# A change to a kernel

A Trainium2 kernel in Tile. Each change is traced through the code before it is run; then its result is given, and at the end why.

## The inputs

From the reference program:

~~~python
D_MODEL = 2048
BATCH = 1
SEQ = 256
DEPTH = 1
GRID_W = 64
D_MIX = D_MODEL
NH_A = 4
DH_A = D_MIX // 2 // NH_A
W_A = NH_A * DH_A
NH_B = 8
DH_B = (D_MIX - W_A) // NH_B
W_B = NH_B * DH_B
CHUNK = 64
WIN_ROWS_MAX = 8
WIN_COLS = 16
D_FF = ((8 * D_MODEL // 3 + 255) // 256) * 256
CONV_W = 3
N_MOD = 6
N_GATES = 4 * NH_A
IN_SIZES = (W_A, W_A, W_A, W_A, N_GATES, W_B, W_B, W_B)
IN_COLS = sum(IN_SIZES)
IN_SPLITS = tuple(int(s) for s in np.cumsum(IN_SIZES)[:-1])
EPS = 1e-6
HEAD_DIM = 64
A_Q_HEADS = 16
A_KV_HEADS = 4
A_GROUP = A_Q_HEADS // A_KV_HEADS
WINDOW = 128
B_HEADS = 16
BLOCK = 128
D_FF_2 = ((8 * D_MODEL // 3 + 255) // 256) * 256
A_Q_W = A_Q_HEADS * HEAD_DIM
A_KV_W = A_KV_HEADS * HEAD_DIM
B_W = B_HEADS * HEAD_DIM
IN_SPLITS_2 = (A_Q_W, A_KV_W, A_KV_W, B_W, B_W, B_W, D_MODEL, D_MODEL)
IN_WIDTH = sum(IN_SPLITS_2)
IN_OFFSETS = tuple(int(o) for o in np.cumsum(IN_SPLITS_2)[:-1])
_drawn_inputs = setup_inputs
def setup_inputs(seed=0):
    out = dict(first_inputs(seed))
    for name, value in second_inputs(seed + 1).items():
        if name != "x":
            out[name + "_2"] = value
    return out
def setup_inputs(seed=0):
    import zlib
    import numpy as np
    out = dict(_drawn_inputs(seed))
    spreads = {}
    factors = {'g_norm1': 7.778,
     'g_head_a': 8.0,
     'rpb': 8.0,
     'g_norm2': 7.418,
     'conv_b': 8.0,
     'norm_mix_g_2': 5.243,
     'sink_logits_2': 20.412,
     'norm_ffn_g_2': 4.088,
     'norm_final_g_2': 7.626}
    for name, (base, spread) in spreads.items():
        noise = np.random.default_rng([zlib.crc32(name.encode()), seed]).standard_normal(out[name].shape)
        drawn = base * np.exp(spread * noise) if base else spread * noise
        out[name] = __import__('jax').numpy.asarray(drawn.astype(out[name].dtype))
    for name, factor in factors.items():
        out[name] = (out[name] * factor).astype(out[name].dtype)
    return out
~~~

## The kernel

This version passes the check below. Parts that the changes do not touch are left out, as marked.

~~~python
from contextlib import ExitStack
import concourse.bass as bass
import concourse.tile as tile
from concourse import mybir
from concourse._compat import with_exitstack
F32 = mybir.dt.float32
F32R = mybir.dt.float32r
AF = mybir.ActivationFunctionType
ALU = mybir.AluOpType
PSUM = bass.MemoryType.PSUM
P = 128
T = 256
D = 2048
KD = 16
FF = 5632
NFF = 44
# ... lines 17 to 25 stand in the diff
for _n, _w in VEC:
    VOFF[_n] = _o
    _o += _w
# ... lines 29 to 34 stand in the diff
        self.pool = pool
        self.free_list = list(range(n))
        self.n = n
        self.low = n
        self.k = 0
    def get(self, name, dt=F32, shape=(P, 512)):
        assert self.free_list, "arena is full"
        i = self.free_list.pop(0)
        self.low = min(self.low, len(self.free_list))
        self.k += 1
        t = self.pool.tile(list(shape), dt, tag=f"a{i}", bufs=1, name=f"{name}_{self.k}")
        return Slot(i, t)
    def put(self, *slots):
        for s in slots:
            assert s.live
            s.live = False
            self.free_list.append(s.i)
class Slot:
    def __init__(self, i, t):
        self.i, self.t, self.live = i, t, True
    def __getitem__(self, k):
# ... lines 56 to 101 stand in the diff
    const = ctx.enter_context(tc.tile_pool(name="const", bufs=1))
    wpool = ctx.enter_context(tc.tile_pool(name="wpool", bufs=1))
    apool = ctx.enter_context(tc.tile_pool(name="apool", bufs=1))
    mpool = ctx.enter_context(tc.tile_pool(name="mpool", bufs=1))
# ... lines 106 to 119 stand in the diff
    acc = const.tile([P, T], F32, tag="acc", name="acc")
    accy = const.tile([P, T], F32, tag="accy", name="accy")
    gp = [const.tile([P, T + 2], F32, tag=f"gp{i}", name=f"gp{i}") for i in range(2)]
    def vc(name, i=0):
        o = VOFF[name] + i
        return vec[:, o:o + 1]
    ident = cst[:, C_ID:C_ID + P]
# ... lines 127 to 135 stand in the diff
    def tmp():
        return small("tmp", T, 8)
    def mm(out, lhsT, rhs, start, stop_):
        PE.matmul(out, lhsT, rhs, start=start, stop=stop_, skip_group_check=True)
    def split_pair(src, pair):
        S.copy(pair[:, 0:T], src)
        V.tensor_sub(pair[:, T:2 * T], src, pair[:, 0:T].bitcast(F32))
    def rstd(src, out, n, w=T):
        t = tmp()[:, :w]
        b = tmp()[:, :w]
        V.tensor_scalar(t, src, 1.0 / n, EPS, ALU.mult, ALU.add)
        S.preload_act_table_set("natural_log_exp_and_others")
        S.activation(b, t, AF.Ln)
        S.activation(out, b, AF.Exp, scale=-0.5)
        V.tensor_mul(b, out, out)
# ... lines 151 to 285 stand in the diff
                mm(o, ah, lo, False, False)
                mm(o, al, hi, False, i == n - 1)
        return ps
    side = []
    def run_side(n=1):
        for _ in range(n):
            if side:
                for f in side.pop(0):
                    f()
    def pipeline(units, names):
        out = []
        for k in range(len(units) + names - 1):
            step = []
            for s in range(names - 1, -1, -1):
                if 0 <= k - s < len(units):
                    step.append(units[k - s][s])
            out.append(step[::-1])
        return out
# ... lines 304 to 321 stand in the diff
        names = ("gi", "gf", "F", "M", "e", "g")
        rows["slots"] = [ar.get("rows") for _ in range(3)]
        for j, n in enumerate(names):
            rows[n] = rows["slots"][j // 2][:, (j % 2) * T:(j % 2) * T + T]
        gi, gf, e, F, g, M = (rows[n][0:R] for n in ("gi", "gf", "e", "F", "g", "M"))
        V.tensor_scalar(gi, ps[0:R, 0:T], vec[0:R, VOFF["bi"]:VOFF["bi"] + 1], None, ALU.add)
        V.tensor_copy(gf, ps[64:64 + R, 0:T])
        V.tensor_scalar(gf, gf, vec[0:R, VOFF["bf"]:VOFF["bf"] + 1], None, ALU.add)
        V.scalar_tensor_tensor(e, gf, -1.0, gf, ALU.mult, ALU.min)
        S.preload_act_table_set("natural_log_exp_and_others")
        S.activation(e, e, AF.Exp)
        S.activation(e, e, AF.Ln, bias=1.0)
        V.scalar_tensor_tensor(gf, gf, 0.0, e, ALU.min, ALU.subtract)
        V.memset(F, 0.0)
        V.memset(M, 0.0)
        o4 = ones[0:4, :]
        V.tensor_tensor_scan(F[0:4, :], o4, gf[0:4, :], 0.0, ALU.mult, ALU.add)
        V.tensor_tensor_scan(F[32:36, ::-1], ones[32:36, :], gf[32:36, ::-1], 0.0, ALU.mult, ALU.add)
        V.tensor_sub(g, gi, F)
        V.tensor_tensor_scan(M[0:4, :], o4, g[0:4, :], -3e38, ALU.mult, ALU.max)
        V.tensor_tensor_scan(M[32:36, ::-1], ones[32:36, :], g[32:36, ::-1], -3e38, ALU.mult, ALU.max)
        V.tensor_add(e, F, M)
        S.activation(e, e, AF.Exp, scale=-1.0)
        V.tensor_scalar_mul(M, M, -1.0)
    def gate_cols():
        ps = bank("t")
        for tt in range(2):
            for j, n in enumerate(("M", "e")):
                o = (j * 2 + tt) * R
                PE.transpose(ps[:, o:o + R], rows[n][0:R, tt * P:(tt + 1) * P], ident[0:R, 0:R])
        rows["cols"] = small("gcols", 4 * R, 1)
        V.tensor_copy(rows["cols"], ps[:, 0:4 * R])
        ar.put(rows["slots"][0], rows["slots"][1])
    hn = {}
    def mlstm(h):
# ... lines 357 to 402 left out
        def stage_b():
            pT = bank("s")
            for tt in range(2):
                for sb in range(2):
                    PE.transpose(pT[:, sb * T + tt * P:sb * T + (tt + 1) * P],
                                 s["A"][:, tt * T + sb * P:tt * T + (sb + 1) * P], ident)
            AT = ar.get("AT")
            S.copy(AT[:], pT)
            ar.put(s["A"])
            s["AT"] = AT
        def stage_c():
            po = bank("s")
            for d in range(2):
                for sb in range(2):
                    mm(po[:, d * T:(d + 1) * T], va[h][:, sb * T + d * P:sb * T + (d + 1) * P],
                       s["AT"][:, sb * T:(sb + 1) * T], sb == 0, sb == 1)
            ar.put(s["AT"], va[h])
            ht, sq = ar.get("ht"), ar.get("sq")
            V.tensor_copy(ht[:], po)
            S.activation(sq[:], po, AF.Square)
            s["ht"], s["sq"] = ht, sq
        def stage_d():
            pq = bank("t")
            for d in range(2):
                mm(pq[:, 0:T], ones[:, 0:P], s["sq"][:, d * T:(d + 1) * T], d == 0, d == 1)
            ar.put(s["sq"])
            r = tmp()
            rstd(pq[:, 0:T], r, 256)
            ht = s["ht"]
            for d in range(2):
                V.tensor_mul(ht[:, d * T:(d + 1) * T], ht[:, d * T:(d + 1) * T], r)
# ... lines 434 to 440 stand in the diff
            Tb = ar.get("T")
            r = A["rpb"]
            for rq in range(4):
                src = bass.AP(tensor=r.tensor, offset=r.offset + (h * 15 + 4 + rq) * 127,
                              ap=[[1, 64], [127, 4], [1, 64]])
                p0 = (rq % 2) * 64
                SY.dma_start(Tb[p0:p0 + 64, (rq // 2) * T:(rq // 2 + 1) * T].rearrange("p (a b) -> p a b", a=4), src)
            for qt in range(2):
# ... lines 449 to 454 stand in the diff
                mm(ps[:, qt * T:(qt + 1) * T], qs[:, hh * T + qt * P:hh * T + (qt + 1) * P],
                   ks[:, hh * T:(hh + 1) * T], True, True)
            mx = small("na_m", 2)
            sm = small("na_s", 2)
            for qt in range(2):
                c = slice(qt * T, (qt + 1) * T)
                V.tensor_tensor_reduce(Pm[:, c], s["T"][:, c], ps[:, c], 1.0, -3e38, ALU.add, ALU.max, mx[:, qt:qt + 1])
            ar.put(s["T"])
            V.tensor_scalar_mul(mx, mx, -1.0)
            for qt in range(2):
                c = slice(qt * T, (qt + 1) * T)
                S.activation(Pm[:, c], Pm[:, c], AF.Exp, bias=mx[:, qt:qt + 1], accum_out=sm[:, qt:qt + 1])
            V.reciprocal(sm, sm)
            for qt in range(2):
                c = slice(qt * T, (qt + 1) * T)
                V.tensor_scalar_mul(Pm[:, c], Pm[:, c], sm[:, qt:qt + 1])
            s["P"] = Pm
        def stage_b():
            pT = bank("s")
            for qt in range(2):
                for sb in range(2):
                    PE.transpose(pT[:, sb * T + qt * P:sb * T + (qt + 1) * P],
                                 s["P"][:, qt * T + sb * P:qt * T + (sb + 1) * P], ident)
            PT = ar.get("PT")
            S.copy(PT[:], pT)
# ... lines 480 to 537 stand in the diff
        if j % 2 == 0:
# ... lines 539 to 546 stand in the diff
        for d in range(2):
            c = slice(d * T, (d + 1) * T)
            V.scalar_tensor_tensor(o[:, c], hn[h][:, c], vc("ghead", h * 2 + d), o[:, c], ALU.mult, ALU.mult)
            m = ar.get("mix", F32R)
            split_pair(o[:, c], m)
            mix[8 + h * 2 + d] = m
        ar.put(o, hn[h])
    xs = []
    for b in range(8):
        x = ar.get("x1")
        SY.dma_start(x[:], A["xT"][b])
        xs.append(x)
    def xb(b):
        return xs[b // 2][:, (b % 2) * T:(b % 2) * T + T]
    def sq_acc(src, dst, first):
        if first:
            S.activation(dst, src, AF.Square)
        else:
            t = tmp()
            S.activation(t, src, AF.Square)
            G.tensor_tensor(dst, dst, t, ALU.add)
# ... lines 568 to 580 stand in the diff
    hs = []
    for b in range(16):
# ... lines 583 to 589 stand in the diff
    ffs = []
    for half in range(2):
        ffs = []
        for i in range(HFF):
            n = half * HFF + i
            g_ = gp[i % 2]
            pg = fm(16, hs)
            S.copy(g_[:, 1:T + 1], pg)
            t = tmp()
            def w(j):
                return vc("cw", j * NFF + n)
            V.tensor_scalar_mul(t, g_[:, 0:T], w(0))
            V.scalar_tensor_tensor(t, pg, w(1), t, ALU.mult, ALU.add)
            V.scalar_tensor_tensor(t, g_[:, 2:T + 2], w(2), t, ALU.mult, ALU.add)
            S.activation(t, t, AF.Gelu, bias=vc("cb", n))
            pu = fm(16, hs)
            V.tensor_mul(t, pu, t)
# ... lines 607 to 620 stand in the diff
                V.tensor_scalar_mul(yt, xb(b), vc("gf", b))
                sq_acc(yt, accy, b == 0)
                z = ar.get("y", F32R)
                S.activation(z[:, 0:T], yt, AF.Copy, scale=vc("gmix", b))
                V.scalar_tensor_tensor(z[:, T:2 * T], yt, vc("gmix", b), z[:, 0:T].bitcast(F32), ALU.mult, ALU.subtract)
                y.append(z)
        ar.put(*ffs)
    inv2 = small("inv2", T, 1)
    ps = bank("t")
    mm(ps[:, 0:T], ones[:, 0:P], acc, True, True)
    mm(ps[:, T:2 * T], ones[:, 0:P], accy, True, True)
    rstd(ps[:, 0:T], inv2, D)
    v2 = tmp()
    V.tensor_mul(v2, inv2, inv2)
    V.tensor_mul(v2, ps[:, T:2 * T], v2)
    rstd(v2, inv, D)
    V.tensor_mul(inv, inv, inv2)
    V.tensor_scalar_mul(inv8, inv, 0.125)
    pc = bank("t")
    for tt in range(2):
        mm(pc[:, tt:tt + 1], acc[:, tt * P:(tt + 1) * P], ones[:, 0:1], True, True)
        mm(pc[:, 2 + tt:3 + tt], accy[:, tt * P:(tt + 1) * P], ones[:, 0:1], True, True)
    rstd(pc[:, 0:2], invc[:, 0:2], D, 2)
    vcol = small("vcol", 2, 1)
    V.tensor_mul(vcol, invc[:, 0:2], invc[:, 0:2])
    V.tensor_mul(vcol, pc[:, 2:4], vcol)
    rstd(vcol, invc[:, 2:4], D, 2)
    V.tensor_mul(invc[:, 0:2], invc[:, 0:2], invc[:, 2:4])
    def put_v(ps, v):
        for tt in range(2):
# ... lines 651 to 654 left out
        ps = fm(16, y)
# ... lines 656 to 658 left out
        ps = fm(16, y)
        V.tensor_mul(k2[:, b * T:(b + 1) * T], ps, inv)
    v2s = ar.get("v2")
    ps = tm(16, y)
# ... lines 663 to 782 left out
    for g in range(4):
        qs, ks, vs = ar.get("qb2"), ar.get("kb2"), ar.get("vb2")
# ... lines 785 to 792 left out
        ps = tm(16, y)
# ... lines 794 to 808 left out
        V.scalar_tensor_tensor(xb(b), xb(b), vc("gf", b), inv2, ALU.mult, ALU.mult)
# ... lines 810 to 812 left out
        ps = bank("m")
# ... lines 814 to 826 left out
        ps = fm(16, mg)
# ... lines 828 to 834 left out
    ps = bank("t")
    mm(ps[:, 0:T], ones[:, 0:P], acc, True, True)
    rstd(ps[:, 0:T], inv, D)
    for half in range(2):
        ffs = []
        for i in range(HFF):
            pg = fm(16, z)
            t = tmp()
            V.tensor_mul(t, pg, inv)
            S.activation(t, t, AF.Silu)
            pu = fm(16, z)
            u = tmp()
            V.tensor_mul(u, pu, inv)
            V.tensor_mul(t, t, u)
            f = ar.get("ff", F32R)
            split_pair(t, f)
            ffs.append(f)
        if half == 1:
            ar.put(*z)
        for b in range(16):
            ps = fm(HFF, ffs)
            V.tensor_add(xb(b), ps, xb(b))
            if half == 1:
                sq_acc(xb(b), acc, b == 0)
                V.tensor_scalar_mul(xb(b), xb(b), vc("gfin", b))
        ar.put(*ffs)
    ps = bank("t")
    mm(ps[:, 0:T], ones[:, 0:P], acc, True, True)
    rstd(ps[:, 0:T], inv, D)
    for b in range(16):
# ... lines 865 to 870 stand in the diff
    i = {k: np.asarray(v) for k, v in inputs.items()}
    cat = np.concatenate
    def chunks(tiles):
        n = tiles.shape[0]
        assert n % CT == 0
        return np.ascontiguousarray(tiles.reshape(n // CT, CT, P, P).transpose(0, 2, 1, 3)).reshape(n // CT, P, CT * P)
    def blocks(w):
        k, c = w.shape
        return w.reshape(k // P, P, c // P, P).transpose(2, 0, 1, 3).reshape(-1, P, P)
    def pairs(w):
        k, c = w.shape
        return w.reshape(k // P, P, c // 256, 2, P).transpose(2, 0, 3, 1, 4).reshape(-1, P, P)
    def glu(w, half):
        a = w.reshape(KD, P, 2, 2, HFF, P)[:, :, :, half]
        return a.transpose(3, 2, 0, 1, 4).reshape(-1, P, P)
    def col(v):
        return v.reshape(-1, P).T
    o = {}
    w = i["w_in"][0]
# ... lines 890 to 906 stand in the diff
    wu = cat([wu[:, FF:], wu[:, :FF]], 1)
    wd = i["w_down"][0]
    vu, vd = i["w_ffn_in_2"][0], i["w_ffn_down_2"][0]
    for h in range(2):
        o[f"w_up{h}"] = chunks(glu(wu, h))
        o[f"w_dn{h}"] = chunks(blocks(wd[h * HFF * P:(h + 1) * HFF * P]))
        o[f"v_up{h}"] = chunks(glu(vu, h))
        o[f"v_dn{h}"] = chunks(blocks(vd[h * HFF * P:(h + 1) * HFF * P]))
# ... lines 915 to 918 left out
    vq = cat([vq[:, h * 64:(h + 1) * 64] for pr in SWA_HEADS for h in pr], 1)
    t = [blocks(vq), blocks(vk), pairs(vv)]
    for g in range(4):
        c = slice(g * 256, (g + 1) * 256)
        t += [blocks(vqb[:, c]), blocks(vkb[:, c]), pairs(vvb[:, c])]
    t.append(np.stack([blocks(vga).reshape(16, KD, P, P), blocks(vgb).reshape(16, KD, P, P)], 1).reshape(-1, P, P))
    o["v_in"] = chunks(cat(t))
    ba, bb = i["w_branch_a_2"][0], i["w_branch_b_2"][0]
# ... lines 927 to 942 stand in the diff
    put("g2", col(i["g_norm2"][0]))
    put("cw", cat([col(i["conv_w"][0][j]) for j in range(3)], 1))
    put("cb", col(i["conv_b"][0]))
    put("gf", col(i["g_final"]))
    put("gmix", col(i["norm_mix_g_2"][0]))
    put("gffn", col(i["norm_ffn_g_2"][0]))
    put("gfin", col(i["norm_final_g_2"]))
    bg = i["b_gates"][0]
    for n, name, at in ((0, "bi", 0), (1, "bf", 0), (2, "bi", 32), (3, "bf", 32)):
        vec[at:at + 4, VOFF[name]] = bg[n * 4:n * 4 + 4]
    o["vec"] = vec
    rp = np.zeros((8, 15, 127), np.float32)
    rp[:, :, 48:79] = i["rpb"][0]
    o["rpb"] = rp
    o["sink"] = np.ascontiguousarray(i["sink_logits_2"][0].reshape(1, 16))
    cst = np.zeros((P, NCST), np.float32)
    a = np.arange(P)
    cst[:, C_ID:C_ID + P] = a[:, None] == a[None]
    cst[:, C_TRI:C_TRI + P] = np.where(a[:, None] >= a[None], -1.0, 0.0)
    q, k = 63 - a % 64, np.arange(T) % 64
    lo = np.clip(q - 8, 0, 48)[:, None]
    cst[:, C_NA:C_NA + T] = np.where((k[None] >= lo) & (k[None] < lo + 16), 0.0, NEG)
    d0 = a[:, None] - a[None]
    d1 = 128 + a[:, None] - np.arange(T)[None]
    cst[:, C_DIST:C_DIST + P] = np.where(d0 >= 0, d0, -NEG)
# ... lines 968 to 974 stand in the diff
    from concourse.bass_utils import run_bass_kernel_spmd
    arrays = layout(inputs)
    nc = bacc.Bacc("TRN2", target_bir_lowering=False, num_devices=1)
    aps = {n: nc.dram_tensor(f"in_{n}", a.shape, F32, kind="ExternalInput").ap() for n, a in arrays.items()}
    aps["out"] = nc.dram_tensor("out_0", (8, P, 512), F32, kind="ExternalOutput").ap()
    with tile.TileContext(nc) as tc:
        two_blocks_kernel(tc, aps)
    r = run_bass_kernel_spmd(nc, [{f"in_{n}": a for n, a in arrays.items()}], core_ids=[0])
    got = np.asarray(r.results[0]["out_0"]).reshape(8, P, 2, T).transpose(0, 2, 1, 3).reshape(D, T)
    return np.ascontiguousarray(got.T).reshape(1, T, D)
~~~

## The check

Each version is built for the chip and then run in the instruction-level simulator with its race detector on. The run must end, and the outputs must be finite and agree with the reference within bounds. A version can fail by a data race, a semaphore race, a deadlock, NaN or inf, wrong values, a read of memory that it has not written, or a refusal by the build. The simulator fills memory that was never written with NaN and refuses most reads of bytes that still belong to an earlier tile. Tile gives a tile its slot at its first write; tiles of one tag take their slots in the order in which the code first writes them, while other ready work may be reordered; a deadlock over slots is found when the kernel is built.

## Change 1, to the kernel above

~~~diff
--- before.py
+++ after.py
@@ -17,9 +17,8 @@
 HFF = 22
 EPS = 1e-6
 CT = 8
-NB0 = 14
 NEG = -1e30
-VEC = [("c", 16), ("b_ada", 96), ("g1", 16), ("ghead", 8), ("g2", 16), ("cw", 132), ("cb", 44), ("gf", 16),
+VEC = [("b_ada", 96), ("g1", 16), ("ghead", 8), ("g2", 16), ("cw", 132), ("cb", 44), ("gf", 16),
        ("gmix", 16), ("gffn", 16), ("gfin", 16), ("bi", 1), ("bf", 1)]
 VOFF = {}
 _o = 0
@@ -29,6 +28,35 @@
 NVEC = _o
 C_ID, C_TRI, C_NA, C_DIST = 0, 128, 256, 512
 NCST = 512 + 384
+ADA_COLS = [c for k in range(16) for c in (16 + k, k)] + [n * 16 + k for n in (2, 4, 3, 5) for k in range(16)]
+NBA = 12
+NBJ = 19
+RATE = 2.2
+WA = (0, 1, 2, 3)
+WB = ()
+WREST = ()
+GROUPS = [4, 4, 4, 4]
+JOBS = ([("g", 0)] + [("ka", j) for j in range(NBA - 8, 8)] + [("va", j) for j in range(4)]
+        + [x for p in range(4) for x in (("qb", 2 * p), ("qb", 2 * p + 1), ("kb", 2 * p), ("kb", 2 * p + 1), ("vb", p))])
+OA = [("oa", j) for j in range(8)]
+def w_in_order():
+    at = {"g": 16, "ka": 8, "va": 17, "qb": 25, "kb": 33, "vb": 41, "oa": 49}
+    def job(kind, j, k0, k1):
+        if kind in ("va", "vb"):
+            return [(k, at[kind] + 2 * j + c) for k in range(k0, k1) for c in range(2)]
+        return [(k, at[kind] + j) for k in range(k0, k1)]
+    order, whole, k0 = [], [], 0
+    def put(tiles, w):
+        order.extend(tiles)
+        whole.extend([w] * len(tiles))
+    for gi, g in enumerate(GROUPS):
+        put([(k, b) for k in range(k0, k0 + g) for b in range(NBA)], gi in WA)
+        for kind, j in JOBS[:NBJ]:
+            put(job(kind, j, k0, k0 + g), gi in WB)
+        k0 += g
+    for n, (kind, j) in enumerate(JOBS[NBJ:] + OA):
+        put(job(kind, j, 0, KD), n in WREST)
+    return order, {c for c in range(len(order) // CT) if all(whole[c * CT:(c + 1) * CT])}, whole
 SWA_HEADS = [(b, 4 + b) for b in range(4)] + [(8 + b, 12 + b) for b in range(4)]
 class Arena:
     def __init__(self, pool, n):
@@ -56,46 +84,63 @@
         assert self.live
         return self.t[k]
 class Stream:
-    def __init__(self, nc, pool, nraw, nsplit):
+    def __init__(self, nc, pool, nraw, nhi, nlo):
         self.nc, self.pool = nc, pool
-        self.nraw, self.nsplit = nraw, nsplit
-        self.chunks = []
-        self.raw, self.cut = {}, {}
-        self.nd = self.ns = 0
+        self.nraw, self.nhi, self.nlo = nraw, nhi, nlo
+        self.chunks, self.whole = [], []
+        self.raw, self.hi, self.lo = {}, {}, {}
+        self.nd = self.nh = self.nl = 0
         self.cur, self.pos = -1, 0
-    def add(self, ap):
+        self.steady()
+        self.filler = None
+    def steady(self):
+        self.ahead_hi, self.ahead, self.loads = self.nhi - 1, self.nlo - 1, self.nraw - 1
+    def add(self, ap, whole=()):
         for j in range(ap.shape[0]):
             self.chunks.append(ap[j])
-    def load(self, ap, n):
-        t = self.pool.tile([P, CT * P], F32, tag="raw", bufs=self.nraw, name="raw")
-        self.nc.sync.dma_start(t[:, :n], ap)
-        return t
-    def split(self, raw, n):
-        hi = self.pool.tile([P, CT * P], F32R, tag="whi", bufs=self.nsplit, name="whi")
-        lo = self.pool.tile([P, CT * P], F32R, tag="wlo", bufs=self.nsplit, name="wlo")
-        self.nc.scalar.copy(hi[:, :n], raw[:, :n])
-        self.nc.vector.tensor_sub(lo[:, :n], raw[:, :n], hi[:, :n].bitcast(F32))
-        return hi, lo
+            self.whole.append(j in whole)
     def want_load(self, j):
         while self.nd <= min(j, len(self.chunks) - 1):
-            self.raw[self.nd] = self.load(self.chunks[self.nd], CT * P)
+            t = self.pool.tile([P, CT * P], F32, tag="raw", bufs=self.nraw, name="raw")
+            self.nc.sync.dma_start(t, self.chunks[self.nd])
+            self.raw[self.nd] = t
             self.nd += 1
-    def want_split(self, j):
-        while self.ns <= min(j, len(self.chunks) - 1):
-            self.want_load(self.ns)
-            self.cut[self.ns] = self.split(self.raw.pop(self.ns), CT * P)
-            self.ns += 1
+    def want_hi(self, j):
+        while self.nh <= min(j, len(self.chunks) - 1):
+            self.want_load(self.nh)
+            if self.whole[self.nh]:
+                self.nh += 1
+                continue
+            t = self.pool.tile([P, CT * P], F32R, tag="whi", bufs=self.nhi, name="whi")
+            self.nc.scalar.copy(t, self.raw[self.nh])
+            self.hi[self.nh] = t
+            self.nh += 1
+    def want_lo(self, j):
+        while self.nl <= min(j, len(self.chunks) - 1):
+            self.want_hi(self.nl)
+            if self.whole[self.nl]:
+                self.nl += 1
+                continue
+            t = self.pool.tile([P, CT * P], F32R, tag="wlo", bufs=self.nlo, name="wlo")
+            self.nc.vector.tensor_sub(t, self.raw.pop(self.nl), self.hi[self.nl].bitcast(F32))
+            self.lo[self.nl] = t
+            self.nl += 1
     def next(self, w):
         if self.cur < 0 or self.pos == CT:
-            self.cut.pop(self.cur, None)
+            for d in (self.raw, self.hi, self.lo):
+                d.pop(self.cur, None)
             self.cur += 1
             self.pos = 0
-            self.want_split(self.cur + self.nsplit - 1)
-            self.want_load(self.cur + self.nsplit + self.nraw - 2)
-        hi, lo = self.cut[self.cur]
+            self.want_hi(self.cur + self.ahead_hi)
+            self.want_lo(self.cur + self.ahead)
+            self.want_load(self.cur + self.ahead + self.loads)
+            if self.filler:
+                self.filler()
         s = slice(self.pos * P, (self.pos + w) * P)
         self.pos += w
-        return hi[:, s], lo[:, s]
+        if self.whole[self.cur]:
+            return self.raw[self.cur][:, s], None
+        return self.hi[self.cur][:, s], self.lo[self.cur][:, s]
 @with_exitstack
 def two_blocks_kernel(ctx: ExitStack, tc: tile.TileContext, A: dict, stop: str = ""):
     nc = tc.nc
@@ -106,14 +151,13 @@
     psum = ctx.enter_context(tc.tile_pool(name="psum", bufs=1, space=PSUM))
     ctx.enter_context(tc.manual_schedule())
     V, S, G, SY, PE = nc.vector, nc.scalar, nc.gpsimd, nc.sync, nc.tensor
-    ar = Arena(apool, 59)
+    ar = Arena(apool, 63)
     vec = const.tile([P, NVEC], F32, tag="vec", name="vec")
     cst = const.tile([P, NCST], F32, tag="cst", name="cst")
     ones = const.tile([P, T], F32, tag="ones", name="ones")
     sink = const.tile([P, 16], F32, tag="sink", name="sink")
-    modc = const.tile([P, 64], F32, tag="modc", name="modc")
+    adac = const.tile([P, 96], F32, tag="adac", name="adac")
     a2 = const.tile([P, 16], F32, tag="a2", name="a2")
-    silc = const.tile([P, 16], F32, tag="silc", name="silc")
     inv = const.tile([P, T], F32, tag="inv", name="inv")
     inv8 = const.tile([P, T], F32, tag="inv8", name="inv8")
     invc = const.tile([P, 4], F32, tag="invc", name="invc")
@@ -127,9 +171,11 @@
     ntri = cst[:, C_TRI:C_TRI + P]
     namask = cst[:, C_NA:C_NA + T]
     distm = cst[:, C_DIST:C_DIST + 384]
+    rings = {"m": [0, 1, 2], "s": [3, 4, 5, 6], "t": [7]}
     def bank(tag, w=512):
-        n = {"m": 3, "s": 4, "t": 1}[tag]
-        t = psum.tile([P, 512], F32, tag=f"ps_{tag}", bufs=n, name=f"ps_{tag}")
+        r = rings[tag]
+        r.append(r.pop(0))
+        t = psum.tile([P, 512], F32, tag=f"ps{r[-1]}", bufs=1, name=f"ps{r[-1]}")
         return t[:, :w]
     def small(tag, w, bufs=2):
         return mpool.tile([P, w], F32, tag=tag, bufs=bufs, name=tag)
@@ -151,135 +197,139 @@
         V.tensor_mul(b, b, t)
         V.tensor_scalar(b, b, -0.5, 1.5, ALU.mult, ALU.add)
         V.tensor_mul(out, out, b)
-    st = Stream(nc, wpool, 5, 4)
+    st = Stream(nc, wpool, 5, 5, 4)
+    st.add(A["w_in"], w_in_order()[1])
+    for name in ("w_out", "w_up0", "w_dn0", "w_up1", "w_dn1",
+                 "v_in", "v_br", "v_out", "v_up0", "v_dn0", "v_up1", "v_dn1"):
+        st.add(A[name])
     SY.dma_start(vec, A["vec"])
+    cbc = [ar.get("cbc") for _ in range(4)]
+    for q in range(4):
+        SY.dma_start(cbc[q][0:1, :], A["c"][:, q * 512:(q + 1) * 512])
     xs = []
     for b in range(8):
         x = ar.get("x")
         SY.dma_start(x[:], A["xT"][b])
         xs.append(x)
-    SY.dma_start(cst, A["cst"])
-    SY.dma_start(sink, A["sink"].to_broadcast([P, 16]))
     V.memset(ones, 1.0)
     for g_ in gp:
         V.memset(g_, 0.0)
-    S.activation(silc, vec[:, VOFF["c"]:VOFF["c"] + 16], AF.Silu)
+    for o in (16, 64):
+        c = slice(VOFF["b_ada"] + o, VOFF["b_ada"] + o + 16)
+        V.tensor_scalar(vec[:, c], vec[:, c], 1.0, None, ALU.add)
     class Ada:
-        GROUPS = [2, 4, 3, 5]
+        BUFS = 8
         def __init__(self):
-            self.i = 0
-            self.acc = None
+            self.i = self.nl = 0
+            self.t = {}
+            self.part = None
+        def load(self, upto):
+            while self.nl <= min(upto, 383):
+                t = ar.get("ada")
+                SY.dma_start(t[:], A["ada"][self.nl])
+                self.t[self.nl] = t
+                self.nl += 1
         def steps(self, n):
-            for _ in range(n):
-                if self.i < 128:
-                    self.step()
+            while n > 0 and self.i < 384:
+                self.step()
+                n -= 1
+        def upto(self, n):
+            self.steps(n - self.i)
         def step(self):
-            g, q = divmod(self.i, 8)
+            i = self.i
             self.i += 1
-            t = wpool.tile([P, 2, 512], F32, tag="ada", bufs=2, name="ada")
-            SY.dma_start(t.rearrange("p a b -> p (a b)"), A["ada1"][g * 8 + q])
-            if q == 0:
-                self.acc = wpool.tile([P, 512], F32, tag="adaacc", bufs=2, name="adaacc")
-            for j in range(2):
-                kt = 2 * q + j
-                sc = silc[:, kt:kt + 1]
-                if kt == 0:
-                    V.tensor_scalar_mul(self.acc, t[:, j], sc)
-                else:
-                    V.scalar_tensor_tensor(self.acc, t[:, j], sc, self.acc, ALU.mult, ALU.add)
-            if q == 7:
-                ps = bank("t")
-                for f in range(4):
-                    mm(ps[:, f:f + 1], self.acc[:, f * P:(f + 1) * P], ones[:, 0:1], True, True)
-                part, fb = divmod(g * 4, 16)
-                o = VOFF["b_ada"] + self.GROUPS[part] * 16 + fb
-                V.tensor_add(modc[:, g * 4:g * 4 + 4], ps[:, 0:4], vec[:, o:o + 4])
+            self.load(i)
+            pair, r = divmod(i, 8)
+            q, j = divmod(r, 2)
+            c = pair * 2 + j
+            if r == 0:
+                self.part = small("adap", 8, 3)
+            t = self.t.pop(i)
+            pr = self.part
+            first = vc("b_ada", ADA_COLS[c]) if q == 0 else pr[:, r - 2:r - 1]
+            out = adac[:, c:c + 1] if q == 3 else pr[:, r:r + 1]
+            V.tensor_tensor_reduce(t[:], t[:], cbc[q][:], 1.0, first, ALU.mult, ALU.add, out)
+            ar.put(t)
+            self.load(i + self.BUFS)
+            if self.i == 384:
+                ar.put(*cbc)
     ada = Ada()
-    GA1, SC2, SH2, GA2 = 0, 16, 32, 48
-    sq2 = ar.get("sq2")
-    sq1 = ar.get("sq1")
+    GA1, SC2, SH2, GA2 = 32, 48, 64, 80
+    ada.load(7)
+    st.want_load(1)
+    for q in range(4):
+        ps = bank("s")
+        mm(ps, ones[0:1, 0:P], cbc[q][0:1, :], True, True)
+        S.activation(cbc[q][:], ps, AF.Silu)
+    sq = [ar.get("sq") for _ in range(2)]
     for b in range(8):
-        if b == 0:
-            S.activation(sq2[:], xs[b][:], AF.Square)
-        else:
-            S.activation(sq1[:], xs[b][:], AF.Square)
-            V.tensor_add(sq2[:], sq2[:], sq1[:])
-    V.tensor_add(acc, sq2[:, 0:T], sq2[:, T:2 * T])
-    ar.put(sq2, sq1)
+        t = sq[b] if b < 2 else ar.get("sqt")
+        S.activation(t[:], xs[b][:], AF.Square)
+        if b > 1:
+            V.tensor_add(sq[b % 2][:], sq[b % 2][:], t[:])
+            ar.put(t)
+    S.preload_act_table_set("natural_log_exp_and_others")
+    V.tensor_add(sq[0][:], sq[0][:], sq[1][:])
+    V.tensor_add(acc, sq[0][:, 0:T], sq[0][:, T:2 * T])
+    ar.put(*sq)
     ps = bank("t")
     mm(ps[:, 0:T], ones[:, 0:P], acc, True, True)
+    ada.steps(2)
     rstd(ps[:, 0:T], inv, D)
     for b in range(8):
         for j in range(2):
-            V.tensor_mul(xs[b][:, j * T:(j + 1) * T], xs[b][:, j * T:(j + 1) * T], inv)
-    for name in ("w_in", "w_out", "w_up0", "w_dn0", "w_up1", "w_dn1",
-                 "v_in", "v_br", "v_out", "v_up0", "v_dn0", "v_up1", "v_dn1"):
-        st.add(A[name])
-    HW = NB0 * P // 2
-    kb = [bank("m") for _ in range(3)] + [bank("s") for _ in range(4)]
-    hs = []
-    def k_outer(kt, cuts):
-        h = hs[kt]
-        for half in range(2):
-            hi, lo = cuts[half]
-            for b in range(NB0 // 2):
-                blk = half * (NB0 // 2) + b
-                o = kb[blk // 2][:, (blk % 2) * T:(blk % 2) * T + T]
-                w = slice(b * P, (b + 1) * P)
-                first = kt == 0 and blk % 2 == 0
-                mm(o, hi[:, w], h[:, 0:T], first, False)
-                mm(o, hi[:, w], h[:, T:2 * T], False, False)
-                mm(o, lo[:, w], h[:, 0:T], False, kt == KD - 1)
-    def ada_block(fb):
-        ac = tmp()
-        for q in range(4):
-            t = st.load(A["ada0"][fb * 4 + q], 1024)
-            for j in range(4):
-                kt = q * 4 + j
-                sc = silc[:, kt:kt + 1]
-                if kt == 0:
-                    V.tensor_scalar_mul(ac, t[:, j * T:(j + 1) * T], sc)
-                else:
-                    V.scalar_tensor_tensor(ac, t[:, j * T:(j + 1) * T], sc, ac, ALU.mult, ALU.add)
-        ps = bank("t")
-        mm(ps[:, 0:1], ac[:, 0:P], ones[:, 0:1], True, True)
-        mm(ps[:, 1:2], ac[:, P:2 * P], ones[:, 0:1], True, True)
-        m = small("mcol", 2)
-        V.tensor_scalar(m[:, 0:1], ps[:, 0:1], vc("b_ada", 16 + fb), 1.0, ALU.add, ALU.add)
-        V.tensor_mul(m[:, 0:1], m[:, 0:1], vc("g1", fb))
-        V.tensor_add(m[:, 1:2], ps[:, 1:2], vc("b_ada", fb))
-        x = xs[fb // 2]
-        xv = x[:, (fb % 2) * T:(fb % 2) * T + T]
-        V.tensor_scalar(xv, xv, m[:, 0:1], m[:, 1:2], ALU.mult, ALU.add)
+            G.tensor_tensor(xs[b][:, j * T:(j + 1) * T], xs[b][:, j * T:(j + 1) * T], inv, ALU.mult)
+    SY.dma_start(cst, A["cst"])
+    SY.dma_start(sink, A["sink"].to_broadcast([P, 16]))
+    hs, full = [], []
+    late = []
+    def make_h(k):
+        x = xs[k // 2]
+        xv = x[:, (k % 2) * T:(k % 2) * T + T]
+        m = small("mcol", 1, 3)
+        V.tensor_mul(m, adac[:, 2 * k:2 * k + 1], vc("g1", k))
+        S.activation(xv, xv, AF.Identity, bias=adac[:, 2 * k + 1:2 * k + 2], scale=m)
         h = ar.get("h", F32R)
-        split_pair(xv, h)
-        if fb % 2:
-            ar.put(x)
+        S.copy(h[:, 0:T], xv)
         hs.append(h)
-    for fb in range(KD):
-        raws = [st.load(A["w_in0"][fb * 2 + i], HW) for i in range(2)] if False else None
-        ada_block(fb)
-        raws = [st.load(A["w_in0"][fb * 2 + i], HW) for i in range(2)]
-        cuts = [st.split(r, HW) for r in raws]
-        k_outer(fb, cuts)
-    st.want_load(st.nraw - 1)
-    def fm(n, acts, ps=None, start=True):
+        full.append(xv)
+        def finish():
+            V.tensor_sub(h[:, T:2 * T], xv, h[:, 0:T].bitcast(F32))
+        late.append(finish)
+    def flush():
+        while late:
+            late.pop(0)()
+    def ada_h(n):
+        for _ in range(n):
+            if ada.i < 128:
+                ada.step()
+                if ada.i % 8 == 3:
+                    flush()
+                if ada.i % 8 == 0:
+                    make_h(ada.i // 8 - 1)
+    def fm(n, acts, ps=None, start=True, k0=0):
         if ps is None:
             ps = bank("m", T)
         for i in range(n):
             hi, lo = st.next(1)
             a = acts[i]
+            if lo is None:
+                mm(ps, hi, full[i + k0], start and i == 0, i == n - 1)
+                continue
             mm(ps, hi, a[:, 0:T], start and i == 0, False)
             mm(ps, hi, a[:, T:2 * T], False, False)
             mm(ps, lo, a[:, 0:T], False, i == n - 1)
         return ps
-    def tm(n, acts):
+    def tm(n, acts, k0=0):
         ps = bank("m")
         for i in range(n):
             hi, lo = st.next(2)
             a = acts[i]
             for tt in range(2):
                 o = ps[:, tt * T:(tt + 1) * T]
+                if lo is None:
+                    mm(o, full[i + k0][:, tt * P:(tt + 1) * P], hi, i == 0 and tt == 0, i == n - 1)
+                    continue
                 ah = a[:, tt * P:(tt + 1) * P]
                 al = a[:, T + tt * P:T + (tt + 1) * P]
                 mm(o, ah, hi, i == 0 and tt == 0, False)
@@ -304,18 +354,6 @@
     qa = [ar.get("qa") for _ in range(4)]
     ka = [ar.get("ka") for _ in range(4)]
     va, gt = [], {}
-    def put_qk(src, dst, scale, eng):
-        if eng == 0:
-            S.activation(dst, src, AF.Copy, scale=scale)
-        else:
-            V.tensor_scalar_mul(dst, src, scale)
-    for i in range(NB0):
-        src = kb[i // 2][:, (i % 2) * T:(i % 2) * T + T]
-        if i < 8:
-            put_qk(src, qa[i // 2][:, (i % 2) * T:(i % 2) * T + T], 1.0, i % 2)
-        else:
-            j = i - 8
-            put_qk(src, ka[j // 2][:, (j % 2) * T:(j % 2) * T + T], 1.0 / 16, i % 2)
     R = 36
     rows = {}
     def gates(ps):
@@ -434,7 +472,7 @@
             hn[h] = ht
         return [stage_a, stage_b, stage_c, stage_d]
     mix = {}
-    def na(h, qs, ks, vs, last):
+    def na(h, pair, last):
         s = {}
         hh = h % 2
         def load_t():
@@ -449,6 +487,7 @@
                 G.tensor_tensor(Tb[:, qt * T:(qt + 1) * T], Tb[:, qt * T:(qt + 1) * T], namask, ALU.add)
             s["T"] = Tb
         def stage_a():
+            qs, ks = qn[pair], kn[pair]
             ps = bank("s")
             Pm = ar.get("P")
             for qt in range(2):
@@ -480,58 +519,107 @@
             ar.put(s["P"])
             s["PT"] = PT
         def stage_c():
+            vs = vn[pair]
             po = bank("t", T)
             for sb in range(2):
                 mm(po, vs[:, sb * T + hh * P:sb * T + (hh + 1) * P], s["PT"][:, sb * T:(sb + 1) * T], sb == 0, sb == 1)
             ar.put(s["PT"])
             if last:
-                ar.put(qs, ks, vs)
+                ar.put(qn[pair], kn[pair], vs)
             m = ar.get("mix", F32R)
             split_pair(po[:, ::-1], m)
             mix[h] = m
         return [load_t, stage_a, stage_b, stage_c]
-    ps = fm(16, hs)
-    gates(ps)
-    for i in range(NB0, 16):
-        ps = fm(16, hs)
-        j = i - 8
-        put_qk(ps, ka[j // 2][:, (j % 2) * T:(j % 2) * T + T], 1.0 / 16, i % 2)
-    ada.steps(2)
-    gate_cols()
-    for h in range(4):
-        ps = tm(16, hs)
-        v = ar.get("va")
-        S.copy(v[:], ps)
-        va.append(v)
-        ada.steps(3)
+    def half(t, j):
+        return t[:, j * T:(j + 1) * T]
+    qn, kn, vn = ([None] * 4 for _ in range(3))
+    dest = {}
+    def job_of(kind, j):
+        if kind == "g":
+            dest["g"] = dest.get("g") or ar.get("gates")
+            return dest["g"][:, 0:T], 1.0
+        if kind == "ka":
+            return half(ka[j // 2], j % 2), 1.0 / 16
+        if kind == "va":
+            if j == len(va):
+                va.append(ar.get("va"))
+            return va[j][:], 1.0
+        t = {"qb": qn, "kb": kn, "vb": vn}[kind]
+        i = j if kind == "vb" else j // 2
+        t[i] = t[i] or ar.get(kind)
+        if kind == "qb":
+            return half(t[i], j % 2)[:, ::-1], float(128 ** -0.5)
+        return (t[i][:] if kind == "vb" else half(t[i], j % 2)), 1.0
+    def run_job(kind, j, k0, k1):
+        ps = (tm if kind in ("va", "vb") else fm)(k1 - k0, hs[k0:k1], k0=k0)
+        to, f = job_of(kind, j)
+        if k0 == 0:
+            S.activation(to, ps, AF.Copy, scale=f)
+        else:
+            V.scalar_tensor_tensor(to, ps, f, to, ALU.mult, ALU.add)
+        if kind == "g" and k1 == KD:
+            gates(dest["g"])
+            ar.put(dest["g"])
+    pa = [psum.tile([P, 512], F32, tag=f"ps{i}", bufs=1, name=f"pa{i}") for i in range(NBA // 2)]
+    rings["m"] = list(range(NBA // 2, 8))
+    def blk_a(i):
+        return half(pa[i // 2], i % 2)
+    side.append([gate_cols])
     side += pipeline([mlstm(h) for h in range(4)], 4)
-    na_units = []
-    for p in range(4):
-        qs, ks, vs = ar.get("qb"), ar.get("kb"), ar.get("vb")
-        for j in range(2):
-            ps = fm(16, hs)
-            V.tensor_scalar_mul(qs[:, j * T:(j + 1) * T][:, ::-1], ps, float(128 ** -0.5))
-            run_side()
-            ada.steps(2)
-        for j in range(2):
-            ps = fm(16, hs)
-            S.copy(ks[:, j * T:(j + 1) * T], ps)
-            run_side()
-            ada.steps(1)
-        ps = tm(16, hs)
-        S.copy(vs[:], ps)
+    side += pipeline([na(h, h // 2, h % 2) for h in range(8)], 4)
+    jb = JOBS[:NBJ]
+    k0 = 0
+    credit = [0.0]
+    def fill():
+        credit[0] += RATE
+        n = int(credit[0])
+        credit[0] -= n
+        if ada.i < 128:
+            ada_h(n)
+        else:
+            flush()
+            ada.steps(n)
+    st.ahead_hi, st.ahead, st.loads = 1, 1, 1
+    for gi_, gs_ in enumerate(GROUPS):
+        last = k0 + gs_ == KD
+        for k in range(k0, k0 + gs_):
+            ada_h(8 * (k + 1) - ada.i)
+            if late and len(hs) == k + 1:
+                flush()
+            if k == 2:
+                st.ahead_hi, st.ahead, st.loads = 2, 2, 3
+            if k == 3:
+                st.steady()
+                ada.BUFS = 9
+            for i in range(NBA):
+                hi, lo = st.next(1)
+                h, o = hs[k], blk_a(i)
+                first = k == 0 and i % 2 == 0
+                if lo is None:
+                    mm(o, hi, full[k], first, k == KD - 1)
+                    continue
+                mm(o, hi, h[:, 0:T], first, False)
+                mm(o, hi, h[:, T:2 * T], False, False)
+                mm(o, lo, h[:, 0:T], False, k == KD - 1)
+        if last:
+            for i in range(NBA):
+                to, f = (half(qa[i // 2], i % 2), 1.0) if i < 8 else (half(ka[i // 2 - 4], i % 2), 1.0 / 16)
+                if i % 2:
+                    S.activation(to, blk_a(i), AF.Copy, scale=f)
+                else:
+                    V.tensor_scalar_mul(to, blk_a(i), f)
+        for n_, (kind, j) in enumerate(jb):
+            run_job(kind, j, k0, k0 + gs_)
+            if last and n_ >= 8 and n_ % 2 == 0:
+                run_side()
+        st.filler = fill
+        k0 += gs_
+    flush()
+    rings["m"] = [0, 1, 2]
+    rest = JOBS[NBJ:]
+    for kind, j in rest:
+        run_job(kind, j, 0, KD)
         run_side()
-        ada.steps(2)
-        na_units += [na(2 * p, qs, ks, vs, False), na(2 * p + 1, qs, ks, vs, True)]
-        if p == 0:
-            nxt = pipeline([None] * 0, 4)
-        base = 0
-        u0, u1 = na_units[-2:]
-        side.append([u0[0], u1[0]])
-        side.append([u0[1]])
-        side.append([u0[2], u1[1]])
-        side.append([u0[3], u1[2]])
-        side.append([u1[3]])
     oa = []
     for j in range(8):
         ps = fm(16, hs)
@@ -539,8 +627,7 @@
             oa.append(ar.get("oa"))
         V.tensor_copy(oa[-1][:, (j % 2) * T:(j % 2) * T + T], ps)
         run_side(1 if j < 7 else 99)
-        ada.steps(2)
-    ar.put(*hs)
+    ar.put(*hs, *xs)
     for h in range(4):
         o = oa[h]
         S.activation(o[:], o[:], AF.Sigmoid)
@@ -568,13 +655,12 @@
     mixl = [mix[i] for i in range(16)]
     for b in range(16):
         ps = fm(16, mixl)
-        V.scalar_tensor_tensor(xb(b), ps, modc[:, GA1 + b:GA1 + b + 1], xb(b), ALU.mult, ALU.add)
+        V.scalar_tensor_tensor(xb(b), ps, adac[:, GA1 + b:GA1 + b + 1], xb(b), ALU.mult, ALU.add)
         sq_acc(xb(b), acc, b == 0)
-        ada.steps(2)
     ar.put(*mixl)
-    while ada.i < 96:
-        ada.steps(1)
-    V.scalar_tensor_tensor(a2, modc[:, SC2:SC2 + 16], 1.0, vec[:, VOFF["g2"]:VOFF["g2"] + 16], ALU.add, ALU.mult)
+    ada.upto(320)
+    st.filler = lambda: ada.steps(2)
+    V.tensor_mul(a2, adac[:, SC2:SC2 + 16], vec[:, VOFF["g2"]:VOFF["g2"] + 16])
     ps = bank("t")
     mm(ps[:, 0:T], ones[:, 0:P], acc, True, True)
     rstd(ps[:, 0:T], inv, D)
@@ -583,7 +669,7 @@
         t = tmp()
         V.scalar_tensor_tensor(t, xb(b), a2[:, b:b + 1], inv, ALU.mult, ALU.mult)
         h = ar.get("h2", F32R)
-        sh = modc[:, SH2 + b:SH2 + b + 1]
+        sh = adac[:, SH2 + b:SH2 + b + 1]
         S.activation(h[:, 0:T], t, AF.Identity, bias=sh)
         V.scalar_tensor_tensor(h[:, T:2 * T], t, sh, h[:, 0:T].bitcast(F32), ALU.add, ALU.subtract)
         hs.append(h)
@@ -607,14 +693,12 @@
             f = ar.get("ff", F32R)
             split_pair(t, f)
             ffs.append(f)
-            if half == 0:
-                ada.steps(2)
         if half == 1:
             ar.put(*hs)
             y = []
         for b in range(16):
             ps = fm(HFF, ffs)
-            V.scalar_tensor_tensor(xb(b), ps, modc[:, GA2 + b:GA2 + b + 1], xb(b), ALU.mult, ALU.add)
+            V.scalar_tensor_tensor(xb(b), ps, adac[:, GA2 + b:GA2 + b + 1], xb(b), ALU.mult, ALU.add)
             if half == 1:
                 sq_acc(xb(b), acc, b == 0)
                 yt = tmp()
@@ -865,6 +949,7 @@
         V.tensor_mul(xb(b), xb(b), inv)
         if b % 2:
             SY.dma_start(A["out"][b // 2], xs[b // 2][:])
+    print("arena low", ar.low)
     assert not side and st.pos == CT and st.cur == len(st.chunks) - 1, (len(side), st.cur, len(st.chunks))
 def layout(inputs):
     import numpy as np
@@ -890,17 +975,12 @@
     wq, wk, wv, wo = (w[:, n * 1024:(n + 1) * 1024] for n in range(4))
     wg = w[:, 4096:4112]
     wqb, wkb, wvb = (w[:, 4112 + n * 1024:4112 + (n + 1) * 1024] for n in range(3))
-    first = cat([wq, wk], 1)[:, :NB0 * P]
-    o["w_in0"] = np.ascontiguousarray(first.reshape(KD, P, 2, NB0 * P // 2).transpose(0, 2, 1, 3)).reshape(KD * 2, P, NB0 * P // 2)
     gpad = np.zeros((D, P), np.float32)
     for n, at in enumerate((0, 64, 32, 96)):
         gpad[:, at:at + 4] = wg[:, n * 4:n * 4 + 4]
-    t = [blocks(gpad), blocks(cat([wq, wk], 1)[:, NB0 * P:]), pairs(wv)]
-    for p in range(4):
-        c = slice(p * 256, (p + 1) * 256)
-        t += [blocks(wqb[:, c]), blocks(wkb[:, c]), pairs(wvb[:, c])]
-    t.append(blocks(wo))
-    o["w_in"] = chunks(cat(t))
+    wall = cat([wq, wk, gpad, wv, wqb, wkb, wvb, wo], 1).reshape(KD, P, 57, P)
+    order = w_in_order()[0]
+    o["w_in"] = chunks(np.stack([wall[k, :, b] for k, b in order]))
     wo_ = i["w_out"][0]
     o["w_out"] = chunks(blocks(cat([wo_[1024:], wo_[:1024]], 0)))
     wu = i["w_up"][0]
@@ -927,16 +1007,13 @@
     ba = cat([ba[h * 64:(h + 1) * 64] for pr in SWA_HEADS for h in pr], 0)
     o["v_br"] = chunks(np.stack([blocks(ba).reshape(16, 8, P, P), blocks(bb).reshape(16, 8, P, P)], 1).reshape(-1, P, P))
     o["v_out"] = chunks(blocks(i["w_out_2"][0]))
-    wa = i["w_ada"][0].reshape(KD, P, 6, KD, P)
-    a0 = np.stack([wa[:, :, 1], wa[:, :, 0]], 3)
-    o["ada0"] = np.ascontiguousarray(a0.reshape(4, 4, P, KD, 256).transpose(3, 0, 2, 1, 4)).reshape(KD * 4, P, 1024)
-    a1 = np.stack([wa[:, :, n] for n in Ada_GROUPS], 0).reshape(4, 8, 2, P, 4, 512)
-    o["ada1"] = np.ascontiguousarray(a1.transpose(0, 4, 1, 3, 2, 5)).reshape(128, P, 1024)
+    wa = i["w_ada"][0].T.reshape(96, P, 4, 512)
+    o["ada"] = np.stack([wa[c, :, q] for n in range(48) for q in range(4) for c in ADA_COLS[2 * n:2 * n + 2]])
     o["xT"] = np.ascontiguousarray(i["x"][0].T.reshape(8, 2, P, T).transpose(0, 2, 1, 3)).reshape(8, P, 512)
     vec = np.zeros((P, NVEC), np.float32)
     def put(name, a):
         vec[:a.shape[0], VOFF[name]:VOFF[name] + a.shape[1]] = a
-    put("c", col(i["c"][0]))
+    o["c"] = i["c"].reshape(1, D)
     put("b_ada", col(i["b_ada"][0]))
     put("g1", col(i["g_norm1"][0]))
     put("ghead", col(i["g_head_a"][0]))
@@ -968,7 +1045,6 @@
     cst[:, C_DIST + P:C_DIST + 384] = np.where((d1 >= 0) & (d1 < 128), d1, -NEG)
     o["cst"] = cst
     return o
-Ada_GROUPS = [2, 4, 3, 5]
 def kernel(**inputs):
     import numpy as np
     import concourse.bacc as bacc
~~~

### Trace

1. Hunks in order.
- Constants: `NB0` and `("c", 16)` go. `ADA_COLS`, `NBA = 12`, `NBJ = 19`, `GROUPS`, `WA` and `w_in_order` arrive.
- `Stream`: tags `raw` 5, `whi` 5, `wlo` 4. Chunks marked `whole` skip the split and are used raw.
- Arena 59 to 63; `modc` becomes `adac` [P, 96]; `silc` goes.
- PSUM tags become `ps0`..`ps7`, bufs=1, handed out by `rings`.
- `Ada` is rewritten on `tensor_tensor_reduce`, with `cbc` and `adap`.
- `make_h`, `late`, `fm`/`tm` with `k0`, `run_job`, and `pa` on ps0..ps5.
- `na` takes a pair index. Later reads move to `adac`. `layout` follows.

2. Does the stream order match the consumer? A group has 4*12 = 48 A tiles, then 19 jobs: g 4, ka 16, va 32, and two pairs at 24 each, which is 100. That makes 148 per group and 592 for four. `rest` is 2*96 and oa 128, so 912 tiles, 114 chunks. `tm` takes two tiles: it starts at 48+4+16 = 68, and every start is even, so no pair straddles a chunk. `wall` has 8+8+1+5*8 = 57 blocks and `at` agrees (g 16, va 17, qb 25, kb 33, vb 41, oa 49).

3. Which chunks are whole? Group 0 covers chunks 0-5. Group 1 covers tiles 148-195, so 19-23 are whole while 18 and 24 are mixed and therefore split. Group 2 begins at 296 = 37*8, so 37-42; group 3 repeats the mixed shape. Job tiles are never in a whole chunk. A mixed chunk gives `hi, lo` to A tiles, which then read `h[:, T:2*T]`.

4. Is that low half written by then? `make_h` leaves it to `late`. At block k, `if late and len(hs) == k + 1: flush()` covers the newest. If `hs` is longer, `ada.i` went past 8(k+1)+3, where `if ada.i % 8 == 3` flushed h[k]. `full[k]` is written by the `AF.Identity` activation before it is appended. `xs` stays until `ar.put(*hs, *xs)`. Closed.

5. Ada indices. Step i gives pair, q, j; `ada` is stacked as n, q, two columns, so index 8n+2q+j. q=0 starts from `b_ada`, q=1,2 read `pr[:, r-2]`, q=3 writes `adac`. No column is read unwritten. The columns interleave (16+k, k), and `make_h` takes 2k as scale and 2k+1 as bias. `for o in (16, 64)` adds 1 to the two scale parts, replacing the former ALU adds. GA1, SC2, SH2, GA2 = 32, 48, 64, 80 follow n = 2, 4, 3, 5. The first 80 columns are finished before `a2` and `sh` are read, by `ada.upto(320)` at the latest; at most 64 steps then remain and run two per chunk in the 88 chunks of w_up0, before GA2. By w_out the filler has run well past the 192 steps that GA1 needs. Column partials lie in SBUF, fp32: legal for VectorE.

6. The broadcast of c: one DMA row, `mm(ps, ones[0:1, 0:P], cbc[q][0:1, :], True, True)` gives all 128 partitions, then Silu overwrites the tile. Output is 512 fp32, one bank. Only row 0 is read before the overwrite, so no unwritten bytes are met.

7. PSUM. `pa` holds ps0..ps5 and `rings["m"]` becomes [6, 7]. Ring s is [3, 4, 5, 6]; would a side stage take ps3 while `pa` lives? `run_side` runs only under `last and n_ >= 8`, after the 12 blocks were copied out. The filler takes no bank. Each shown stage and `run_job` empties its bank before the next request.
Start bits: `first = k == 0 and i % 2 == 0` clears the whole bank once; the odd block then finds clear bits and overwrites. The Trainium skill on PSUM states that rule for disjoint columns with one clear. No `first_mm` hits these banks again.

8. Jobs accumulate in SBUF: k0 = 0 writes by `S.activation`, later groups add `ps*f` onto `to`. The reversed qb view is the same for input and output, element on element. Gates now read SBUF: `ps[64:64 + R, 0:T]` is a one-input copy, so no two-quadrant pair.

9. Arena. cbc 4 + xs 8 + ada 9 + h 16 = 37; qa and ka 8, va 4, two pairs 6, gates 1, rows 3 give 59 of 63 at the gates. After `gate_cols` it is 56 before mlstm's stage. The lines of mlstm's stage_a are left out, so its temporaries are not counted; seven slots remain. In w_up: at most hs 16 + ffs 22 + xs 8 + cbc 4 + ada 9 = 59. The SBUF sum barely moves: arena +8 KiB, `whi` +4, against `ada` 8 and `adaacc` 4 removed.

10. Slots of `raw`. A whole chunk keeps its slot until PE is done, yet `want_load(self.cur + self.ahead + self.loads)` asks cur+7 with 5 slots. Can this lock?
Early: ahead 1, loads 1 ask only for cur+2, so k=0 and 1 load 0..4. At k=2, chunk 3 asks for 8, which needs chunk 3 itself; h[2] is already made. Chunk 4 asks for 9, and h[3] needs ada 24..31, already requested by `self.load(i + self.BUFS)`.

11. The tight place is cur=18 (tile 144, still in group 0). It asks for 25, while 19-23 occupy all five slots. 24 waits for 19 (k=4; ada 32..39 already requested). 25 waits for 20 (tiles 160-167, k=5), which needs ada 40..47. Step 31 requested only up to 39, since `ada.BUFS = 9` is set after it; 40 and later are written after the DMA of raw 25, on the same `SY`. If that queue kept strictly to the written order, raw 25 would hold back the DMAs that free it: a cycle.

12. The stated rule settles much of it: only the tiles of one tag keep their first-write order, and other ready work may be reordered. Ada tiles carry tags `a{i}`, not `raw`, so their DMAs are ready and may pass raw 25. The data dependences hold no cycle: ada 40..47, h[5], chunk 20, raw 25. What `manual_schedule` pins is not printed, so a residue of risk stays here.
In group 2 the filler has carried `ada.i` to about 94 by chunk 36, so h[8]..h[10] exist and the pattern does not recur.

13. The na order: pair 2's stage_a for unit 4 comes at na step 5, after eight `rest` jobs (qb4 to vb2 are five). Unit 6 comes at na step 7, after the tenth job, and `vn[3]` is read later still. `side` has 1+7+11 = 19 steps; 6 + 10 + 7 calls and the 99 drain it. The later `for half` rebinding comes after the last use of `half()`.

14. Weighing: indices, bits, flushes and banks close. The riskiest access is the raw load at cur=18; it closes on the separate tags and permitted reordering. Forecast: the version passes, with a slot deadlock as the leading alternative.

Verdict before the run: it passes the check (chance of passing: 62 in 100).

### Result

The version deadlocked.

~~~text
DeadlockException: Deadlock detected!
Tile raw_821 (needed by I-822, InstDMACopy from kernel.py::105) is waiting for a slot of tag 'raw' (without tag= or offset=, a tile's tag is its name) of pool 'wpool' (bufs=5); all of that tag's slots are held by raw_665, raw_700, raw_730, raw_762, raw_793.
If the tiles on a line above must be live at the same time, raise bufs= for their tag or give some of them another tag.
  line 1056, in kernel: with tile.TileContext(nc) as tc:
~~~

## Trying a fix

Step 11 found it: recounted spacings make raw_821 chunk 25, requested at cur=18, and raw_665 to raw_793 chunks 20-24. Chunk 20 needs ada 40..47, behind chunk 25 on SY. want_load must issue only into slots already released; deeper ada prefetch would cost arena slots.

~~~diff
--- before.py
+++ after.py
@@ -101,5 +101,5 @@
             self.whole.append(j in whole)
     def want_load(self, j):
-        while self.nd <= min(j, len(self.chunks) - 1):
+        while self.nd <= min(j, len(self.chunks) - 1) and len(self.raw) < self.nraw:
             t = self.pool.tile([P, CT * P], F32, tag="raw", bufs=self.nraw, name="raw")
             self.nc.sync.dma_start(t, self.chunks[self.nd])
~~~

self.raw holds exactly the chunks whose reads are not all written, so every raw DMA now waits only on earlier code; the same cycle behind chunk 26 closes too. The risk is a mandatory load being refused: want_hi(cur+4) meets at most four entries, cur to cur+3, so no KeyError follows. No space is added. A race or wrong values that the deadlock hid remain possible, and the left-out lines cannot be checked. Chance of passing: 77 in 100.

The patched version passed the check.

The run confirms that the cycle is gone and that no other fault shows in the simulator; the patched version was not run on a chip. The patch cures the fault: the refused loads come later in the `SY` order, after the ada loads. No run tested separately that chunk 26 would also have locked. Some lead is given up: chunk 24, whose early request at cur=17 was safe, is now first requested at cur=20. Whole chunks and the filler stay.

## Why change 1 failed

The rule: on a queue kept in written order, a load written ahead of the work that frees its slot must not precede a load which that work needs. It is read from the code, and the deadlock and the passing patch bear it out.

Before the change, no such load existed. `want_split` reached cur+3 and `want_load` reached cur+7, and a raw slot was free once its split was written, so after each `next` at most four raw tiles were still to be read. Whole chunks, held until their matmuls, took that margin away.

On a chip. The build stops while the instructions are being ordered, so no program exists and nothing reaches a chip.

The trace in hindsight. Step 12 went wrong. Step 11 had drawn the cycle with the right numbers. Step 12 then closed it with "their DMAs are ready and may pass raw 25", taking the general allowance that other ready work may be reordered as permission on a queue whose order the kernel takes in hand. The line `ctx.enter_context(tc.manual_schedule())` is printed as context in the diff; its name already spoke against relying on reordering. Step 12 left it as a "residue of risk", and step 14 rested the pass on it. A pass that needs the scheduler to move a DMA past an earlier blocked one has no line that closes it.

Step 10's early trips recount correctly, and so does step 12's figure of about 94 for group 2. The trace did not carry the count on through group 1. At cur=19 the request for 26 waits for chunk 21, which block k=6 still reads and which needs ada up to 55, while only those up to 48 had been requested.

To carry over. When a prefetch asks for more loads than its tag has slots, or a change holds those slots longer as the whole chunks do here (the reach of cur+7 is the same before and after the change), under `manual_schedule`, check for each load whether the work that frees its slot needs another load written later on the same queue. If so, treat it as a deadlock rather than trusting a reorder.
